# A change to a kernel

A Trainium2 kernel in Tile. Each change is traced through the code before it is run; then its result is given, and at the end why.

## The inputs

From the reference program:

~~~python
D_MODEL = 1024
BATCH = 1
SEQ = 2048
DEPTH = 2
GRID_W = 64
CTX_LEN = 256
N_EVEN = (DEPTH + 1) // 2
N_ODD = DEPTH // 2
S5_WIDTH = D_MODEL // 2
S5_GROUP = 16
S5_GROUPS = S5_WIDTH // S5_GROUP
S5_STATE = 64
SGU_WIDTH = D_MODEL // 2
SGU_HEADS = 8
SGU_HEAD_DIM = SGU_WIDTH // SGU_HEADS
CHUNK = 128
EVEN_IN = 2 * S5_WIDTH + 3 * SGU_WIDTH
EVEN_SPLITS = [S5_WIDTH, 2 * S5_WIDTH, 2 * S5_WIDTH + SGU_WIDTH, 2 * S5_WIDTH + 2 * SGU_WIDTH]
EVEN_OUT = S5_WIDTH + SGU_WIDTH
CONV_WIDTH = D_MODEL
CONV_K = 31
ODD_IN = 3 * CONV_WIDTH
DN_ALPHA = (2 * DEPTH) ** 0.25
DN_BETA = (8 * DEPTH) ** -0.25
LN_EPS = 1e-5
kernel_name = "hybrid_s5_sgu_conformer_prefix_dit"
_first_inputs = setup_inputs
_narrow_inputs = setup_inputs
~~~

The reference program's inputs, by name, type and shape:

~~~text
x: float32 [1, 2048, 1024]
c: float32 [1, 1024]
ctx: float32 [1, 256, 1024]
c_ctx: float32 [1024]
mod_w: float32 [2, 1024, 3072]
mod_b: float32 [2, 3072]
norm_g: float32 [2, 1024]
norm_b: float32 [2, 1024]
ev_w_in: float32 [1, 1024, 2560]
ev_w_out: float32 [1, 1024, 1024]
s5_lam_re: float32 [1, 2, 32, 64]
s5_lam_im: float32 [1, 2, 32, 64]
s5_log_dt: float32 [1, 2, 32]
s5_b_re: float32 [1, 2, 32, 64, 16]
s5_b_im: float32 [1, 2, 32, 64, 16]
s5_c_re: float32 [1, 2, 32, 16, 64]
s5_c_im: float32 [1, 2, 32, 16, 64]
s5_d: float32 [1, 512]
glu_w: float32 [1, 512, 512]
glu_b: float32 [1, 512]
sgu_ln_g: float32 [1, 512]
sgu_ln_b: float32 [1, 512]
sgu_w: float32 [1, 8, 128, 128]
sgu_b: float32 [1, 8, 128]
od_w_in: float32 [1, 1024, 3072]
od_w_out: float32 [1, 1024, 1024]
dw_w: float32 [1, 31, 1024]
dw_b: float32 [1, 1024]
conv_ln_g: float32 [1, 1024]
conv_ln_b: float32 [1, 1024]
~~~

## The kernel

This version passes the check below. Parts that the changes do not touch are left out, as marked.

~~~python
from contextlib import ExitStack
import numpy as np
import concourse.bass as bass
import concourse.tile as tile
from concourse import mybir
from concourse._compat import with_exitstack
from concourse.masks import make_identity
F32 = mybir.dt.float32
F32R = mybir.dt.float32r
BF16 = mybir.dt.bfloat16
# ... lines 11 to 16 stand in the diff
EPS = 1e-5
NG, NH = 32, 16
L, NCC, NCL = 16, 16, 128
NS = NCC + NCL
COLS = {}
# ... lines 22 to 28 left out
def tile_hybrid_block(ctx: ExitStack, tc: tile.TileContext, A, out):
    nc = tc.nc
    V, S, G, T = nc.vector, nc.scalar, nc.gpsimd, nc.tensor
# ... lines 32 to 35 left out
    const = ctx.enter_context(tc.tile_pool(name="const", bufs=1))
    dram = ctx.enter_context(tc.tile_pool(name="dram", bufs=1, space=DRAM))
    psp = ctx.enter_context(tc.tile_pool(name="psp", bufs=1, space=PSUM))
    work = ctx.enter_context(tc.tile_pool(name="work", bufs=1))
    rp = ctx.enter_context(tc.tile_pool(name="rp", bufs=1, side="right"))
    def ps_mm():
        return psp.tile([128, 512], F32, tag="mm", name="mm", bufs=4)
    def ps_tr():
        return psp.tile([128, 512], F32, tag="tr", name="tr", bufs=4)
    NSL = 24
    def slot(shape=None, dt=F32, name="s4"):
        return rp.tile(shape or [128, 1024], dt, tag="s4", name=name, bufs=NSL)
    def ev(shape=None, dt=F32):
        return rp.tile(shape or [128, 512], dt, tag="ev", name="ev", bufs=6)
    def row(name, shape=None):
        return rp.tile(shape or [128, 1024], F32, tag="row", name=name, bufs=2)
    cb_d = [dram.tile([128, 4, 512], F32, name=f"cb_d{i}") for i in range(4)]
    za_d = [dram.tile([128, 4, 512], F32, name=f"za_d{i}") for i in range(4)]
    pc_d = dram.tile([128, 2 * NG * 16], F32, name="pc_d")
# ... lines 55 to 70 left out
    def split(t, hi, lo, eng):
        S.copy(hi, t)
        eng.tensor_tensor(lo, t, f(hi), op=ALU.subtract)
    def split_new(t, eng, shape=None, sl=None):
        hi, lo = ((sl or slot)(shape, F32R, name=n) for n in ("hi", "lo"))
        split(t, hi, lo, eng)
        return hi, lo
    def stats(pieces):
        st = work.tile([128, 2, 6], F32, tag="bst", name="bst", bufs=4)
        for i, p in enumerate(pieces):
            V.bn_stats(st[:, i, :], p)
        return rstd(st, len(pieces))
    def rstd(st, n):
        mv = work.tile([128, 2], F32, tag="mv", name="mv", bufs=4)
        V.bn_aggr(mv, st[:, :n, :])
        r = work.tile([128, 1], F32, tag="rstd", name="rstd", bufs=4)
        G.tensor_scalar(r, mv[:, 1:2], EPS, None, op0=ALU.add)
        G.tensor_tensor(r, r, mhalf, op=ALU.pow)
        return mv[:, 0:1], r
    def passes(ps, wh, wl, hh, hl, k, nk):
        T.matmul(ps, wh, hh, start=(k == 0), stop=False)
        T.matmul(ps, wh, hl, start=False, stop=False)
        T.matmul(ps, wl, hh, start=False, stop=(k == nk - 1))
    units = []
    def unit(main, pre=(), post=()):
        units.append((main, pre, post))
    def run_units(lead=8, lag=4):
        n = len(units)
        done = set()
        for i in range(n):
            for j in range(i, min(n, i + lead + 1)):
                for q, (ld, fn) in enumerate(units[j][1]):
                    if j - ld <= i and (j, q) not in done:
                        done.add((j, q))
# ... lines 105 to 110 left out
        for i in range(n, n + lag):
            for j in range(max(0, i - lag), n):
                for lg, fn in units[j][2]:
                    if j + lg == i:
                        fn()
# ... lines 116 to 122 stand in the diff
        def split(self):
            self.hi, self.lo = split_new(self.raw, self.eng)
        def pre(self, lead_load=3, lead_split=1):
            return [(lead_load, self.load), (lead_split, self.split)]
    def prod(w, h, nb, mid=None):
        ps = ps_mm()
        for k in range(8):
            m = slice(k * 128, (k + 1) * 128)
            passes(ps, w.hi[:, m], w.lo[:, m], h[nb][k][0], h[nb][k][1], k, 8)
# ... lines 132 to 134 left out
    s5p = tc.tile_pool(name="s5p", bufs=1)
    s5 = s5p.__enter__()
    early = s5.tile([128, 8, 1024], F32, tag="uav", name="early")
    def u9(name, shape=None, dt=F32):
        return s5.tile(shape or [128, 8, 2, NS], dt, tag="u", name=name, bufs=4)
# ... lines 140 to 143 left out
    for n in ("c", "cc"):
        load(sc[n][:1], A[n])
    for n in ("c", "cc"):
        for i in range(2):
            m = slice(i * 512, (i + 1) * 512)
            ps = ps_tr()
            T.matmul(ps, ones, sc[n][:1, m], start=True, stop=True)
            fn = lambda n=n, m=m, ps=ps: S.activation(sc[n][:, m], ps, AF.Silu)
            cc_silu.append(fn) if n == "cc" else fn()
    mwt = {}
    def gemv_load(layer, t):
        mwt[layer, t] = early[:, t % 8 * 2 + t // 8] if layer == 0 and t < 16 and t % 8 < 4 else slot(name="mw")
        load(mwt[layer, t], A["mwT"][layer, t * 128:(t + 1) * 128, :])
    def gemv_mul(layer, t, who):
        o = mcol[:, layer * 24 + t:layer * 24 + t + 1] if who == "c" else ccol[:, t:t + 1]
        b = col(f"mb{layer}", t)
        jk = s5.tile([128, 1024], BF16, tag="jk", name="jk", bufs=1)
        V.scalar_tensor_tensor(jk, mwt[layer, t], 1.0, sc[who], op0=ALU.mult, op1=ALU.mult, accum_out=o)
# ... lines 162 to 165 left out
    class H:
# ... lines 167 to 172 left out
        def high(self, q):
# ... lines 174 to 177 left out
            hi, lo = (slot([128, 2, 512], F32R, name=n) for n in ("hi", "lo"))
# ... lines 179 to 182 left out
        def low(self, q, eng):
            hi, lo = self.hl[q]
            eng.tensor_tensor(lo, self.raw[q], f(hi), op=ALU.subtract)
        def high_one(self, k):
# ... lines 187 to 190 left out
            hi, lo = (t[:, e] for t in self.hl[q])
# ... lines 192 to 194 left out
        def low_one(self, k, eng):
            q, e = divmod(k, 2)
            hi, lo = self.t[k]
            eng.tensor_tensor(lo, self.raw[q][:, e], f(hi), op=ALU.subtract)
# ... lines 199 to 248 left out
    LP = s5.tile([128, 2, 5, NG], F32, name="LP")
    LA = s5.tile([128, 2, 2, NG], F32, name="LA")
# ... lines 251 to 260 left out
        for ri, sh in ((1, 0.0), (0, 0.25)):
# ... lines 262 to 273 left out
        for ri in range(2):
            S.activation(LP[:, ri, 0], LP[:, ri, 0], AF.Sin)
    def s5_powers():
        for ri in range(2):
# ... lines 278 to 285 left out
    def s5_tables():
        PN = slot([128, 2, NG, 16], name="PN")
        G.memset(PN[:, 0, :, 0:1], 1.0)
        G.memset(PN[:, 1, :, 0:1], 0.0)
        for ri in range(2):
            S.copy(PN[:, ri, :, 1], LP[:, ri, 0])
        pk["w"] = ptw = slot(name="ptw")
        for i in range(1, 4):
# ... lines 294 to 296 left out
            pr, pi = (PN[:, ri, :, :n] for ri in range(2))
            t3 = ptw[:, :NG * n].rearrange("p (g n) -> p g n", g=NG)
            orr, oi = (PN[:, ri, :, n:2 * n] for ri in range(2))
            V.tensor_tensor(orr, pr, a, op=ALU.mult)
            V.tensor_tensor(t3, pi, b, op=ALU.mult)
            V.tensor_tensor(orr, orr, t3, op=ALU.subtract)
            V.tensor_tensor(oi, pr, b, op=ALU.mult)
            V.tensor_tensor(t3, pi, a, op=ALU.mult)
            V.tensor_tensor(oi, oi, t3, op=ALU.add)
        pk["n"] = PN
    def s5_order():
        PN = pk["n"]
        PC = slot([128, 2, NG, 16], name="PC")
        pk["B"] = PB = row("PB", [128, 2, NG, 16])
        for ri in range(2):
            S.copy(PC[:64, ri, :, 0:15], PN[:64, ri, :, 1:16])
            S.copy(PC[:64, ri, :, 15], LP[:64, ri, 4])
            S.copy(PC[64:, ri, :, 1:16], PN[64:, ri, :, 15:0:-1])
            S.copy(PC[64:, ri, :, 0], LP[64:, ri, 4])
            for J in range(2):
                o = PB[:, ri, :, J * 8:J * 8 + 8]
                G.tensor_copy(o[:64], PN[:64, ri, :, 8 - J * 8:16 - J * 8])
                G.tensor_copy(o[64:, :, ::-1], PN[64:, ri, :, J * 8:J * 8 + 8])
        store(pc_d, PC.rearrange("p a g k -> p (a g k)"))
    def s5_bbar():
        ni = LP[:, 1, 0]
        V.tensor_scalar(nr, LP[:, 0, 0], -1.0, None, op0=ALU.add)
        V.tensor_tensor(fr, nr, lre, op=ALU.mult)
        V.tensor_tensor(x0, ni, lim, op=ALU.mult)
        V.tensor_tensor(fr, fr, x0, op=ALU.add)
        V.tensor_tensor(fr, fr, den, op=ALU.mult)
        V.tensor_tensor(fi, ni, lre, op=ALU.mult)
        V.tensor_tensor(x0, nr, lim, op=ALU.mult)
        V.tensor_tensor(fi, fi, x0, op=ALU.subtract)
        V.tensor_tensor(fi, fi, den, op=ALU.mult)
        bq = [t[:, i * 512:(i + 1) * 512].rearrange("p (g h) -> p g h", g=NG)
              for t in (pk["w"], slot(name="bq")) for i in range(2)]
        bc = lambda t: t.unsqueeze(2).to_broadcast([128, NG, NH])
        for i, (b, fx) in enumerate(((0, fr), (1, fi), (1, fr), (0, fi))):
            V.tensor_tensor(bq[i], BB[:, b], bc(fx), op=ALU.mult)
# ... lines 337 to 345 stand in the diff
    w0t = {}
# ... lines 347 to 357 stand in the diff
            gemv_load(0, 8 + 2 * q + e)
            if q == 0:
                if e == 0:
                    w0t[q] = slot([128, 2, 512], name="w0")
                    for b in range(2):
                        h[b].raw[q] = slot([128, 2, 512], name="hx")
                load(w0t[q][:, e], A["w0"][e * 128:(e + 1) * 128, :])
                for b in range(2):
                    load(h[b].raw[q][:, e], A["xT"][e * 128:(e + 1) * 128, b * 512:(b + 1) * 512])
            elif e == 0:
                h[0].load(q)
                w0_load(q)
# ... lines 370 to 378 stand in the diff
    s5_angles()
    hB = [H(2), H(3)]
    hC = [H(0), H(1)]
    ccq = []
# ... lines 383 to 386 left out
    def put_ua(ps, ct, c0, n=512, eng=S):
        (S.copy if eng is S else V.tensor_copy)(UA[:, ct, c0:c0 + n], ps[:, :n])
    gemv_mul(0, 0, "c")
    gemv_mul(0, 8, "c")
    for k in range(8):
# ... lines 392 to 394 left out
        if k == 4:
            load(BB.rearrange("p a g h -> p (a g h)"), A["s5"][:, 3 * NG:3 * NG + 1024])
# ... lines 397 to 406 left out
        if k == 0:
            h[0].low_one(k, V)
        if k < 7:
            gemv_mul(0, k + 1, "c")
        if k:
# ... lines 412 to 440 stand in the diff
    def hc_load(q):
        hx[q] = slot([128, 4, 256], name="hc")
        load(hx[q], A["ctxT"][q * 512:(q + 1) * 512, :].rearrange("(k p) n -> p k n", p=128))
    def hc_split(q):
        x = hx[q]
        hi, lo = (slot([128, 4, 256], F32R, name=n) for n in ("hi", "lo"))
        for k in range(4):
# ... lines 448 to 460 stand in the diff
        for q in range(5):
# ... lines 462 to 474 stand in the diff
        return main
    U = [None] * 4
    zc, zx = {}, {}
    def z_lat(ct):
        zc[ct] = [slot([128, 4, 2, 8, NH], name="Z") for _ in range(2)]
        for q in range(4):
            ps = ps_tr()
            J, j0 = divmod(q * 4, 8)
            for i in range(4):
                T.transpose(ps[:, (3 - i) * 128:(4 - i) * 128], UA[:, ct, 256 + q * 4 + i::L], ident)
            for gh in range(2):
                o, i_ = zc[ct][gh][:, :, J, 4 - j0:8 - j0, :], ps.rearrange("c (j g h) -> c g j h", j=4, g=8)[:, gh * 4:gh * 4 + 4]
                S.copy(o, i_) if gh else V.tensor_copy(o, i_)
    def u_lat(ct):
        U[ct] = u9("U")
        for g2 in range(4):
            ps = ps_tr()
            for gi in range(2):
                gl = g2 * 2 + gi
                for J in range(2):
                    T.transpose(ps[:, (gi * 2 + J) * 128:(gi * 2 + J + 1) * 128],
                                zc[ct][gl // 4][:, gl % 4, J].rearrange("c j h -> c (j h)"), ident)
            g = g2 * 2
            o, i_ = U[ct][:, g:g + 2, :, NCC:], ps.rearrange("p (g J c) -> p g J c", g=2, J=2)
            S.copy(o, i_) if g2 % 2 else V.tensor_copy(o, i_)
    def z_ctx(ct):
        zx[ct] = [slot([16, 4, 2, 8, NH], name="Z") for _ in range(2)]
        for q in range(4):
            ps = ps_tr()
            J, j0 = divmod(q * 4, 8)
            for i in range(4):
                T.transpose(ps[:16, (3 - i) * 128:(4 - i) * 128], UA[:, ct, q * 4 + i:256:L], ident)
            for gh in range(2):
                o, i_ = zx[ct][gh][:, :, J, 4 - j0:8 - j0, :], ps[:16].rearrange("c (j g h) -> c g j h", j=4, g=8)[:, gh * 4:gh * 4 + 4]
                S.copy(o, i_) if gh else V.tensor_copy(o, i_)
    def u_ctx(ct):
        ps = ps_tr()
        for gl in range(8):
            for J in range(2):
                T.transpose(ps[:, (gl * 2 + J) * 16:(gl * 2 + J + 1) * 16],
                            zx[ct][gl // 4][:, gl % 4, J].rearrange("c j h -> c (j h)"), ident[:16, :16])
        V.tensor_copy(U[ct][:, :, :, :NCC],
# ... lines 517 to 519 left out
    for ct in range(4):
# ... lines 521 to 523 left out
    for ct in range(4):
        mid = {}
        if ct:
            mid = {1: [run(z_lat, ct - 1)], 3: [run(z_ctx, ct - 1)], 5: [run(u_lat, ct - 1)], 7: [run(u_ctx, ct - 1)]}
        unit(b_ua(ct, 1, mid), h_pre(hB, 1, 2, 1) if ct == 0 else [])
# ... lines 529 to 535 stand in the diff
        t1 = ev().rearrange("p (g j h) -> p g j h", g=2, j=16)
        sh = [128, 2, 16, 16]
        pr, pi = (pk["B"][:, i, g0:g0 + 2, :].unsqueeze(3).to_broadcast(sh) for i in range(2))
        br, bi = (BB[:, i, g0:g0 + 2, None, :].to_broadcast(sh) for i in range(2))
        re, im = x[:, 0], x[:, 1]
        E.tensor_tensor(re, pr, br, op=ALU.mult)
        E.tensor_tensor(t1, pi, bi, op=ALU.mult)
        E.tensor_tensor(re, re, t1, op=ALU.subtract)
        E.tensor_tensor(im, pr, bi, op=ALU.mult)
        E.tensor_tensor(t1, pi, br, op=ALU.mult)
        E.tensor_tensor(im, im, t1, op=ALU.add)
    vbl = {}
    def v_tr(b):
        for gi in range(2):
            ps = ps_tr()
            for J in range(2):
                for ri in range(2):
                    i = J * 2 + ri
                    T.transpose(ps[:, i * 128:(i + 1) * 128],
                                blt[b][:, ri, gi, J * 8:(J + 1) * 8].rearrange("p j h -> p (j h)"), ident)
            vbl[b * 2 + gi] = bl = ev()
# ... lines 557 to 563 stand in the diff
            bl = vbl.pop(g)
            pv = ps_mm()
            pv3 = pv[:, :2 * NS].rearrange("p (r s) -> p r s", r=2)
            for ri in range(2):
# ... lines 568 to 579 stand in the diff
            s = step[0]
# ... lines 581 to 592 stand in the diff
        sw["w"] = wsT = row("wsT", [128, 8, 128])
        load(wsT, A["wsT"])
        sgb = ev()
        load(sgb, A["sgb"].to_broadcast([128, 512]))
        for hd in range(8):
            load(bsb[(hd % 2) * 64:(hd % 2) * 64 + 64, hd // 2, :], A["bs"][hd:hd + 1].to_broadcast([64, 128]))
        for ct in range(4):
            ps = ps_tr()
            for e in range(2):
                hd = ct * 2 + e
                T.matmul(ps[e * 64:e * 64 + 64, :128], sgb[:, hd * 64:hd * 64 + 64], wsT[:, hd, :], start=True, stop=True)
            V.tensor_tensor(bsb[:, ct], bsb[:, ct], ps[:, :128], op=ALU.add)
    rest = [(0, t) for t in range(16, 24)] + [(1, t) for t in range(24)]
    cnt = [0]
    def gemv_pre():
        cnt[0] += 1
        if not rest or cnt[0] % 3 == 0:
            return []
        a = rest.pop(0)
# ... lines 612 to 618 stand in the diff
                def main(w=w, nb=nb, z=z, i=i):
                    mid = more[i] if more else {}
                    for fn in mid.get(-1, ()):
                        fn()
                    ps = prod(w, h, nb, mid)
# ... lines 624 to 631 left out
    def rest_units(hf, h, first=()):
# ... lines 633 to 635 left out
        def alloc():
            for nb in range(2):
                gv[nb] = u9("gv", [128, 4, 512])
        def alloc2():
            for nb in range(2):
                sg[nb] = u9("sg", [128, 4, 512])
        for base, dst in ((8, gv), (4, sg)):
            ws = [W(A["w1"][base + ct]) for ct in range(4)]
# ... lines 644 to 694 left out
        for ct, nb in END if hf else PLAIN:
# ... lines 696 to 719 left out
    for i, n in zip(range(2, 8), (3, 3, 3, 3, 2, 2)):
        at = ((-1, 2, 5), (2, 5, 7)) if n == 3 else ((-1, 4), (4, 7))
# ... lines 722 to 730 left out
    for i, ct in ((3, 0), (4, 1), (5, 2), (7, 3)):
        hook(i, 7, u_store, ct)
    yv = {}
    def y_consts():
        yv["PC"] = row("PC", [128, 2, NG, 16])
        load(yv["PC"].rearrange("p a g k -> p (a g k)"), pc_d)
        yv["scc"] = row("scc", [128, 2, NG, NH])
        load(yv["scc"].rearrange("p a g h -> p (a g h)"), A["s5"][:, 3 * NG + 1024:])
        yv["dd"] = s5.tile([16, NG], F32, name="dd")
        load(yv["dd"], A["dd"])
    def y_signs():
        V.tensor_scalar(yv["scc"][:, 1], yv["scc"][:, 1], -1.0, None, op0=ALU.mult)
    Ub, cl, t1s, bps, Ms, Hys = {}, {}, {}, {}, {}, {}
    def y_u(b):
        ct, o = b // 2, (b % 2) * 4
        Ub[b] = slot([128, 4, 2, NCL], name="U")
        load(Ub[b], u_d[ct].rearrange("p (g J s) -> p g J s", g=8, J=2)[:, o:o + 4, :, NCC:])
    def tab_parts(b):
        g0 = b * 4
        sh = [128, 4, 16, NH]
        pr, pi = (yv["PC"][:, i, g0:g0 + 4, :].unsqueeze(3).to_broadcast(sh) for i in range(2))
        c_r, c_n = (yv["scc"][:, i, g0:g0 + 4, None, :].to_broadcast(sh) for i in range(2))
        return pr, pi, c_r, c_n
    clr = {}
# ... lines 755 to 761 stand in the diff
            eng.tensor_tensor(lo[:, :, :16], raw, f(hi)[:, :, :16], op=ALU.subtract)
            eng.tensor_tensor(lo[:, :, 16], yv["scc"][:, ri, g], f(hi)[:, :, 16], op=ALU.subtract)
    def tab_a(b):
# ... lines 765 to 771 stand in the diff
    bpt = []
    def bp_zero():
        for _ in range(2):
            bpt.append([ev([128, 4, 2, 48], F32R) for _ in range(2)])
            for t in bpt[-1]:
                G.tensor_scalar(t.rearrange("p g r e -> p (g r e)").rearrange("p (a b) -> p a b", a=3),
                                ident[:, None, :].to_broadcast([128, 3, 128]), 0.0, None, op0=ALU.mult)
    def bp_fill(b):
        bps[b] = bpt[b % 2]
        for d in range(2):
            pd = slice(d * 64, d * 64 + 64)
# ... lines 783 to 789 stand in the diff
        cn = slot([128, 4, 16, NH], name="cn")
        V.tensor_tensor(cn, pr, c_n, op=ALU.mult)
        V.tensor_tensor(t1, pi, c_r, op=ALU.mult)
        V.tensor_tensor(cn, cn, t1, op=ALU.subtract)
        clr[b].append(cn)
    def y_k(b, g2):
        kt = slot([16, 2, 31, NH], name="kt")
        M = Ms[b, g2] = slot([128, 2, 384], name="M")
        for e in range(2):
            gi = g2 * 2 + e
            ps = ps_tr()
            for ri in range(2):
                passes(ps[:48, :272], *(t[:, gi, ri, :] for t in bps[b]),
                       *(t[:, ri, gi].rearrange("p e h -> p (e h)") for t in cl[b]), ri, 2)
            p3 = ps[:, :272].rearrange("p (e h) -> p e h", e=17)
            S.copy(kt[:, e, 16:31], p3[:16, 0:15])
            S.copy(kt[:, e, 0:15], p3[32:48, 1:16])
            k0 = kt[:, e, 15]
            V.scalar_tensor_tensor(k0, ident[:16, :16], yv["dd"][:, b * 4 + gi:b * 4 + gi + 1], p3[:16, 16],
                                   op0=ALU.mult, op1=ALU.add)
            V.tensor_tensor(k0, k0, p3[32:48, 16], op=ALU.add)
# ... lines 811 to 813 left out
    def y_h(b):
        VS = state["V"]
        Hy = slot([128, 4, 2, NCL], name="Hy")
        gs = slice(b * 4, b * 4 + 4)
        S.copy(Hy[:64].rearrange("p g r c -> p c r g"), VS[:64, NCC - 1:NS - 1, :, gs])
# ... lines 819 to 825 stand in the diff
    def y_state(b, g2):
        ps = yps[b, g2] = ps_mm()
        for e in range(2):
            gi = g2 * 2 + e
            for ri in range(2):
                hh, hl = (t[:, gi, ri, :] for t in Hys[b])
                ch, cw = (t[:, ri, gi, :16].rearrange("p e h -> p (e h)") for t in cl[b])
                passes(ps[:, e * 256:(e + 1) * 256], hh, hl, ch, cw, ri + 2 * e, 5)
    def y_direct(b, g2):
        ct, o = b // 2, (b % 2) * 4
        if ct not in Yc:
            Yc[ct] = [slot([128, 8, 8, NH], name="Yc") for _ in range(2)]
        ps, M = yps.pop((b, g2)), Ms.pop((b, g2))
        for e in range(2):
            gi = g2 * 2 + e
            y = ps[:, e * 256:(e + 1) * 256]
            T.matmul(y, Ub[b][:, gi, 0, :], M[:, e, 128:384], start=False, stop=False)
            T.matmul(y, Ub[b][:, gi, 1, :], M[:, e, 0:256], start=False, stop=(e == 1))
        gl = o + g2 * 2
        for ih in range(2):
            S.copy(Yc[ct][ih][:, :, gl:gl + 2, :].rearrange("c i g h -> c g i h"),
                   ps.rearrange("c (g i h) -> c g i h", g=2, i=16)[:, :, ih * 8:(ih + 1) * 8])
    ups = {}
    def unchunk(ct, ih, nbs=(2, 3, 0, 1)):
# ... lines 850 to 852 left out
        for i4 in (2 * ih, 2 * ih + 1):
            ps = ups[ct, i4] = ps_tr()
            for e in range(4):
                i = i4 * 4 + e
                T.transpose(ps[:, e * 128:(e + 1) * 128], Yc[ct][ih][:, i % 8].rearrange("c g h -> c (g h)"), ident)
# ... lines 858 to 861 left out
        for nb in nbs:
            S.activation(yg[nb][ct // 2][:, ct % 2].rearrange("p (c i) -> p i c", i=16)[:, i4 * 4:i4 * 4 + 4],
                         p3[:, :, nb * 32:(nb + 1) * 32], AF.Gelu_apprx_tanh)
    hooks0 = [{} for _ in range(8)]
# ... lines 866 to 887 left out
    za_units(1, hB, hooks)
    rest_units(1, hB)
    rest_units(0, hC, (h_pre(hC, 0, 2, 2), h_pre(hC, 1, 2, 2)))
    za_units(0, hC, hooks0)
    run_units()
    def gate_rows(layer):
        g = slot(name="gate") if layer else row("gate")
        for q in range(2):
            ps = ps_tr()
            for e in range(4):
                t = q * 4 + e
                o = layer * 24 + 16 + t
                T.matmul(ps[:, e * 128:(e + 1) * 128], mcol[:, o:o + 1].to_broadcast([128, 128]), ident,
                         start=True, stop=True)
            S.copy(g[:, q * 512:(q + 1) * 512], ps)
        return g
    gb1 = work.tile([128, 2, 8], F32, name="gb1")
    def gb1_prep():
        o0, b0 = COLS["ng0"][0], COLS["nb0"][0]
        V.tensor_tensor(gb1[:, 0], cols[:, o0:o0 + 8], mcol[:, 32:40], op=ALU.mult)
        V.tensor_tensor(gb1[:, 1], cols[:, b0:b0 + 8], mcol[:, 32:40], op=ALU.mult)
        V.tensor_tensor(gb1[:, 1], gb1[:, 1], mcol[:, 24:32], op=ALU.add)
    gw, gwr, yhl = {}, {}, {}
    def gw_load(q):
# ... lines 912 to 918 stand in the diff
        q, e = divmod(k, 2)
        if e == 0:
            yhl[nb, q] = [slot([128, 2, 512], F32R, name=n) for n in ("yh", "yl")]
        hi, lo = (t[:, e] for t in yhl[nb, q])
        split(yg[nb][q][:, e], hi, lo, eng)
        yk[nb, k] = (hi, lo)
    def glu_mm(nb, ps, ks=range(4)):
        for k in ks:
            for ct in range(4):
                m = slice(ct * 128, (ct + 1) * 128)
                passes(ps[ct], gw[k][0][:, m], gw[k][1][:, m], *yk[nb, k], k, 4)
        return ps
    yk = {}
    for b in range(8):
        if b == 7:
            gw_split(1)
            for k in range(2):
                y_split(2, k, V)
# ... lines 937 to 980 left out
    class WO:
        def __init__(self, src, gate, alloc, raw):
            self.src, self.gate, self.alloc, self.raw, self.x, self.hl = src, gate, alloc, raw, {}, {}
        def load(self, k):
            self.x[k] = self.raw(name="wo")
            load(self.x[k], self.src[k * 128:(k + 1) * 128, :])
        def mul(self, k):
            V.tensor_tensor(self.x[k], self.x[k], self.gate, op=ALU.mult)
        def high_low(self, k, eng):
            self.hl[k] = split_new(self.x.pop(k), eng, None, self.alloc)
        def split(self, k, eng):
            self.mul(k)
            self.high_low(k, eng)
        def __getitem__(self, k):
            return self.hl[k]
    def out_half(ps, c, wo, n2, ks=range(8), cols=(0, 512)):
        n = slice(n2 * 512 + cols[0], n2 * 512 + cols[1])
        ps = ps[:, cols[0]:cols[1]]
        for k in ks:
            T.matmul(ps, c[0][:, k], wo[k][0][:, n], start=(k == 0), stop=False)
            T.matmul(ps, c[0][:, k], wo[k][1][:, n], start=False, stop=False)
            T.matmul(ps, c[1][:, k], wo[k][0][:, n], start=False, stop=(k == 7))
    wo = WO(A["wo0"], gate0, slot2, slot2)
    zat = {}
    def glu_load(nb):
        zat[nb] = [slot([128, 2, 512], name="za") for _ in range(2)]
# ... lines 1007 to 1009 left out
        for ct in range(4):
# ... lines 1011 to 1017 left out
    xt, cbt, cat = {}, {}, {}
    def x_load(i):
        tt = order[i]
        xt[i] = slot2(name="x")
        load(xt[i], A["x"][tt * 128:(tt + 1) * 128, :])
    def cb_load(i):
# ... lines 1024 to 1030 stand in the diff
        for k, w, src, eng in ((4, 4, cbt.pop(i), eng), (0, 2, yg[nb][0][:, :, n], V), (2, 2, yg[nb][1][:, :, n], V)):
            split(src, hi[:, k:k + w], lo[:, k:k + w], eng)
    def resid(i, n2, ps):
        n = slice(n2 * 512, (n2 + 1) * 512)
        x = xt[i]
        V.scalar_tensor_tensor(x[:, n], x[:, n], ALPHA, ps, op0=ALU.mult, op1=ALU.add)
    def norm(i):
        x = xt[i]
        mu, rs = stats([x[:, :512], x[:, 512:]])
# ... lines 1040 to 1047 stand in the diff
        h1 = slot([128, 8, 128], name="h1")
        for q in range(2):
            ps = ps_tr()
            for e in range(4):
                k = q * 4 + e
                T.transpose(ps[:, e * 128:(e + 1) * 128], x[:, k * 128:(k + 1) * 128], ident)
# ... lines 1054 to 1060 stand in the diff
        return h1
    class H1:
        def __init__(self, blk):
            self.blk, self.raw, self.t = blk, {}, {}
        def load(self, q):
            self.raw[q] = slot([128, 4, 2, 128], name="hx")
            load(self.raw[q], h1_d[self.blk][:, :, 2 * q:2 * q + 2])
        def split(self, q, eng):
            hi, lo = split_new(self.raw.pop(q), eng, [128, 4, 2, 128])
            for e in range(2):
                self.t[2 * q + e] = (hi[:, :, e], lo[:, :, e])
        def __getitem__(self, k):
            return self.t[k]
    hh = {1: [H1(2), H1(3)], 0: [H1(0), H1(1)], 2: [H1(2), H1(3)]}
    w_first = W(A["w2"][12], V), W(A["w2"][4], V)
    for k in range(4):
        wo.load(k)
    glu_load(2)
    for i in range(2):
        x_load(i)
        cb_load(i)
    ps = glu_mm(2, glu_ps, (3,))
# ... lines 1083 to 1089 stand in the diff
    for i in range(2):
        cat_tile(i)
    glu_load(3)
    for i in (2, 3):
        x_load(i)
# ... lines 1095 to 1106 stand in the diff
    for t, r in ((ag, 0), (ab, 2)):
        load(t, A["rows"][r:r + 1].to_broadcast([128, 1024]))
        S.activation(t, t, AF.Identity, scale=ALPHA)
    ps = [[ps_mm() for _ in range(2)] for _ in range(2)]
    for k in range(8):
        for i in range(2):
            for n2 in range(2):
                out_half(ps[i][n2], cat[i], wo, n2, [k])
    cat_tile(2)
# ... lines 1116 to 1120 left out
    for i in range(2):
        xas.append(norm_xa(i))
    for i in range(2, 16):
        if i + 2 < 16:
            x_load(i + 2)
            cb_load(i + 2)
# ... lines 1127 to 1133 stand in the diff
        if i == 15:
            for w in w_first:
                w.split()
        if i in (5, 6, 9, 10):
# ... lines 1138 to 1144 stand in the diff
        resid(i, 0, pa)
        pb = ps_mm()
        out_half(pb, cat[i], wo, 1)
        if i == 2:
            h1s.append((1, ev_tail(1)))
# ... lines 1150 to 1153 left out
        for j, xa in enumerate(xas):
            store(xa_d[order[i - len(xas) + j]], xa)
        norm(i)
        xas = [norm_xa(i)]
        cat.pop(i)
        if i in (6, 10):
            ps = glu_mm(nb, [ps_tr() for _ in range(4)])
            glu_ew(nb, ps)
        if i == 12:
            for q in range(4):
# ... lines 1164 to 1170 stand in the diff
    store(xa_d[order[15]], xas[0])
    e2p.__exit__(None, None, None)
    yp = ctx.enter_context(tc.tile_pool(name="yp", bufs=1))
    yc = yp.tile([128, 4, 2048], F32, name="yc")
    yr = {0: [yp.tile([128, 4, 1024], F32, name="yr0")]}
    rt = work.tile([128, 4, 31], F32, name="rt")
    load(rt, A["rt"])
    def slot3(shape=None, dt=F32, name="s4"):
        return yp.tile(shape or [128, 1024], dt, tag="s4", name=name, bufs=6)
    def cy(name, shape):
        return yp.tile(shape, F32, tag="cy", name=name, bufs=2)
    class W1(W):
        def pre(self):
            return [(3, self.load), (2, self.split)]
        def load(self):
            self.raw = row("w")
            load(self.raw, self.src)
        def split(self):
            self.hi, self.lo = split_new(self.raw, self.eng, None, slot3)
    taps, taps2 = [], []
    def yr_of(hf, ct):
        if hf == 0:
            return yr[0][0][:, ct]
        if hf not in yr:
            yr[1] = [cy("yr1", [128, 2, 1024]) for _ in range(2)]
        return yr[1][ct // 2][:, ct % 2]
    FAR = (0, 1, 2, 3, 27, 28, 29, 30)
    def rowconv(ct, hf, src):
        y = yr_of(hf, ct)
        S.activation(y, src, AF.Identity, scale=rt[:, ct, 15:16], bias=col("dwb", ct))
        y3 = y.rearrange("p (r w) -> p r w", w=64)
        s3 = src.rearrange("p (r w) -> p r w", w=64)
        def near(k):
            s = k - 15
            a, b = max(0, -s), 64 - max(0, s)
            V.scalar_tensor_tensor(y3[:, :, a:b], s3[:, :, a + s:b + s], rt[:, ct, k:k + 1], y3[:, :, a:b],
                                   op0=ALU.mult, op1=ALU.add)
# ... lines 1208 to 1244 left out
        ps = cps[ct]
# ... lines 1246 to 1258 left out
    def add(w, h, nb, ep, pre=(), post=()):
# ... lines 1260 to 1263 left out
    def gated(ct, h, dst, done=None, ws=None):
# ... lines 1265 to 1277 left out
        for nb in range(2):
# ... lines 1279 to 1285 left out
        for nb in range(2):
# ... lines 1287 to 1313 left out
        for ct in range(4):
# ... lines 1315 to 1328 left out
    for ct in range(4):
# ... lines 1330 to 1347 left out
    for ct in range(4):
# ... lines 1349 to 1368 left out
        for ct in range(4):
            T.transpose(pr[:, ct * 128:(ct + 1) * 128], yr_of(hf, ct)[:, m], ident)
        for ct in range(4):
# ... lines 1372 to 1382 left out
        ps = ps_tr()
# ... lines 1384 to 1397 left out
    def gate_z(tt):
# ... lines 1399 to 1402 left out
        hi, lo = cs[tt] = [slot([128, 8, 128], F32R, name=n) for n in ("chi", "clo")]
        S.copy(hi, t)
        for q, eng in ((0, V), (1, G)):
# ... lines 1406 to 1418 left out
        S.activation(x, x, AF.Identity, scale=rs, bias=nm)
# ... lines 1420 to 1425 left out
        ps = [ps, ps_mm()]
        out_half(ps[0], cs[tt], wo, 1, cols=(0, 256))
# ... lines 1428 to 1440 left out
        for eng, m in pieces:
# ... lines 1442 to 1448 left out
        for eng, m in pieces:
# ... lines 1450 to 1475 left out
    wo = wo1["w"]
# ... lines 1477 to 1483 left out
    ps = [[ps_mm() for _ in range(2)] for _ in range(2)]
# ... lines 1485 to 1562 left out
    ct = i["dw_w"][0][::-1, 512:].T
# ... lines 1564 to 1578 left out
~~~

## The check

Each version is built for the chip and then run in the instruction-level simulator with its race detector on. The run must end, and the outputs must be finite and agree with the reference within bounds. A version can fail by a data race, a semaphore race, a deadlock, NaN or inf, wrong values, a read of memory that it has not written, or a refusal by the build. The simulator fills memory that was never written with NaN and refuses most reads of bytes that still belong to an earlier tile. Tile gives a tile its slot at its first write; tiles of one tag take their slots in the order in which the code first writes them, while other ready work may be reordered; a deadlock over slots is found when the kernel is built.

## Change 1, to the kernel above

~~~diff
--- before.py
+++ after.py
@@ -11,6 +11,7 @@
 I32 = mybir.dt.int32
 AF = mybir.ActivationFunctionType
 ALU = mybir.AluOpType
+AX = mybir.AxisListType
 PSUM = bass.MemoryType.PSUM
 DRAM = bass.MemoryType.DRAM
 ALPHA = float(np.float32(4.0 ** 0.25))
@@ -116,7 +117,7 @@
         units.clear()
     class W:
         def __init__(self, src, eng=None):
-            self.src, self.eng = src, eng or G
+            self.src, self.eng = src, eng or V
         def load(self):
             self.raw = slot(name="w")
             load(self.raw, self.src)
@@ -337,9 +338,9 @@
         V.tensor_tensor(BB[:, 0], bq[0], bq[1], op=ALU.subtract)
         V.tensor_tensor(BB[:, 1], bq[2], bq[3], op=ALU.add)
         for ri in range(2):
-            S.copy(LA[:, 0, ri, :], LP[:, 0, 4])
+            S.copy(LA[:, ri, ri, :], LP[:, 0, 4])
         V.tensor_scalar(LA[:, 1, 0, :], LP[:, 1, 4], -1.0, None, op0=ALU.mult)
-        S.copy(LA[:, 1, 1, :], LP[:, 1, 4])
+        S.copy(LA[:, 0, 1, :], LP[:, 1, 4])
     h = [H(0), H(1)]
     wave = [(ct, nb) for nb in range(2) for ct in range(4)]
     wps = [ps_mm() for _ in range(4)] + [ps_tr() for _ in range(4)]
@@ -347,11 +348,11 @@
     def w0_load(q):
         w0t[q] = slot([128, 2, 512], name="w0")
         load(w0t[q], A["w0"][q * 256:(q + 1) * 256, :].rearrange("(a p) m -> p a m", p=128))
-    w0 = [u9("w0", [128, 2, 8, 128], F32R) for _ in range(4)]
+    w0q = [u9("w0", [128, 2, 2, 512], F32R) for _ in range(4)]
+    def w0(ct, e, k):
+        return w0q[k // 2][:, e, k % 2, ct * 128:(ct + 1) * 128]
     def w0_split(q):
-        for ct in range(4):
-            hi, lo = (w0[ct][:, e, 2 * q:2 * q + 2] for e in range(2))
-            split(w0t[q][:, :, ct * 128:(ct + 1) * 128], hi, lo, G)
+        split(w0t[q], w0q[q][:, 0], w0q[q][:, 1], V)
     def start_loads(q):
         for e in range(2):
             gemv_load(0, 2 * q + e)
@@ -370,9 +371,7 @@
                 h[1].load(q)
     def w0_split1(k):
         q, e = divmod(k, 2)
-        for ct in range(4):
-            hi, lo = (w0[ct][:, p, k] for p in range(2))
-            split(w0t[q][:, e, ct * 128:(ct + 1) * 128], hi, lo, G)
+        split(w0t[q][:, e], w0q[q][:, 0, e], w0q[q][:, 1, e], V)
     start_loads(0)
     load(s5t, A["s5"][:, :3 * NG])
     start_loads(1)
@@ -412,29 +411,29 @@
             h[0].low_one(k, V)
         if k < 7:
             gemv_mul(0, k + 9, "c")
-        h[1].low_one(k, G)
+        h[1].low_one(k, V)
         if k > 4:
             hB[0].high(k - 5)
         if k > 5:
-            hB[0].low(k - 6, V if k % 2 else G)
+            hB[0].low(k - 6, V)
         if k > 2:
             cc_mul(2 if k < 7 else 0)
         if k > 2 and k < 7:
             hB[0].load(k - 3)
         later.run(8 if k else 0)
         for b in range(2):
-            group = [(w0[ct], ps) for (ct, nb), ps in zip(wave, wps) if nb == b]
-            for w, ps in group:
-                T.matmul(ps, w[:, 0, k], h[b][k][0], start=(k == 0), stop=False)
-                T.matmul(ps, w[:, 1, k], h[b][k][0], start=False, stop=False)
-            for w, ps in group:
-                T.matmul(ps, w[:, 0, k], h[b][k][1], start=False, stop=(k == 7))
+            group = [(ct, ps) for (ct, nb), ps in zip(wave, wps) if nb == b]
+            for ct, ps in group:
+                T.matmul(ps, w0(ct, 0, k), h[b][k][0], start=(k == 0), stop=False)
+                T.matmul(ps, w0(ct, 1, k), h[b][k][0], start=False, stop=False)
+            for ct, ps in group:
+                T.matmul(ps, w0(ct, 0, k), h[b][k][1], start=False, stop=(k == 7))
     UA = s5.tile([128, 4, 2304], F32, tag="uav", name="UA")
     for i, ((ct, nb), ps) in enumerate(zip(wave, wps)):
         put_ua(ps, ct, 256 + nb * 512, eng=(S, V)[i % 2])
         if i == 1:
             hB[0].high(3)
-            hB[0].low(2, G)
+            hB[0].low(2, V)
         if i == 3:
             hB[0].low(3, V)
     hx, hc = {}, []
@@ -448,13 +447,13 @@
             kk = 4 * q + k
             for o in (hi, x):
                 S.activation(o[:, k], x[:, k], AF.Identity, scale=ccol[:, 8 + kk:9 + kk], bias=ccol[:, kk:kk + 1])
-        (V if q else G).tensor_tensor(lo, x, f(hi), op=ALU.subtract)
+        V.tensor_tensor(lo, x, f(hi), op=ALU.subtract)
         hc.extend((hi[:, k], lo[:, k]) for k in range(4))
     def ctx_main():
         for ct in range(4):
             ps = ps_tr()
             for k in range(8):
-                passes(ps[:, :256], w0[ct][:, 0, k], w0[ct][:, 1, k], hc[k][0], hc[k][1], k, 8)
+                passes(ps[:, :256], w0(ct, 0, k), w0(ct, 1, k), hc[k][0], hc[k][1], k, 8)
             put_ua(ps, ct, 0, 256)
     def h_pre(h, nb, l0, l1):
         r = [(l0, lambda q=q: h[nb].load(q)) for q in range(4)]
@@ -462,13 +461,13 @@
             if q < 4:
                 r.append((l1, lambda q=q: h[nb].high(q)))
             if q:
-                r.append((l1, lambda q=q: h[nb].low(q - 1, V if q % 2 else G)))
+                r.append((l1, lambda q=q: h[nb].low(q - 1, V)))
         return r
     def b_ua(ct, nb, mid=None):
         def main():
             ps = ps_mm()
             for k in range(8):
-                passes(ps, w0[ct][:, 0, k], w0[ct][:, 1, k], hB[nb][k][0], hB[nb][k][1], k, 8)
+                passes(ps, w0(ct, 0, k), w0(ct, 1, k), hB[nb][k][0], hB[nb][k][1], k, 8)
                 for fn in (mid or {}).get(k, ()):
                     fn()
             put_ua(ps, ct, 256 + 1024 + nb * 512)
@@ -529,7 +528,7 @@
     state = {}
     blt = {}
     def b_table(b):
-        E = G if b % 3 == 2 else V
+        E = V
         g0 = b * 2
         x = slot([128, 2, 2, 16, 16], name="bl")
         blt[b] = x
@@ -557,7 +556,7 @@
             S.copy(bl, ps)
     def v_mm(b):
         if "V" not in state:
-            state["V"] = s5.tile([128, NS, 2, NG], F32, tag="uav", name="VS")
+            state["V"] = s5.tile([128, NS + 2, 2, NG], F32, tag="uav", name="VS")
         VS = state["V"]
         for gi in range(2):
             g = b * 2 + gi
@@ -568,12 +567,12 @@
                 for J in range(2):
                     i = J * 2 + ri
                     T.matmul(pv3[:, ri], bl[:, i * 128:(i + 1) * 128], U[g // 8][:, g % 8, J, :], start=(J == 0), stop=(J == 1))
-            S.copy(VS[:64, :, :, g].rearrange("p s r -> p r s"), pv3[:64])
-            V.tensor_copy(VS[64:, :NCC, :, g].rearrange("p s r -> p r s"), pv3[64:, :, NCC - 1::-1])
-            V.tensor_copy(VS[64:, NCC:, :, g].rearrange("p s r -> p r s"), pv3[64:, :, NS - 1:NCC - 1:-1])
+            S.copy(VS[:64, 2:, :, g].rearrange("p s r -> p r s"), pv3[:64])
+            V.tensor_copy(VS[64:, 2:NCC + 2, :, g].rearrange("p s r -> p r s"), pv3[64:, :, NCC - 1::-1])
+            V.tensor_copy(VS[64:, NCC + 2:, :, g].rearrange("p s r -> p r s"), pv3[64:, :, NS - 1:NCC - 1:-1])
     def u_store(ct):
         store(u_d[ct], U[ct].rearrange("p g J s -> p (g J s)"))
-    step = [1]
+    step = [0]
     def scan(n):
         VS = state["V"]
         for _ in range(n):
@@ -581,12 +580,11 @@
             if s >= NS:
                 return
             step[0] += 1
-            ta = s5.tile([128, 2, NG], F32, tag="ta", name="ta", bufs=2)
-            tb = s5.tile([128, 2, NG], F32, tag="tb", name="tb", bufs=2)
-            V.tensor_tensor(ta, VS[:, s - 1], LA[:, 0], op=ALU.mult)
-            V.tensor_tensor(tb, VS[:, s - 1, ::-1, :], LA[:, 1], op=ALU.mult)
-            V.tensor_tensor(ta, ta, VS[:, s], op=ALU.add)
-            V.tensor_tensor(VS[:, s], ta, tb, op=ALU.add)
+            if s == 0:
+                V.tensor_copy(VS[:, 0], VS[:, 2])
+                continue
+            V.tensor_tensor(VS[:, s:s + 2], VS[:, s - 1].unsqueeze(2).to_broadcast([128, 2, 2, NG]), LA, op=ALU.mult)
+            V.tensor_reduce(VS[:, s], VS[:, s:s + 3].rearrange("p k r g -> p r g k"), axis=AX.X, op=ALU.add)
     bsb = s5.tile([128, 4, 128], F32, name="bsb")
     sw = {}
     def sgu_consts():
@@ -612,7 +610,7 @@
         return [(1, lambda: gemv_load(*a)), (0, lambda: gemv_mul(*a, "c"))]
     def za_units(hf, h, more=None, first=()):
         for ct in range(4):
-            w = W(A["w1"][ct], V if more is hooks0 and ct > 1 else G)
+            w = W(A["w1"][ct])
             for nb in range(2):
                 i = ct * 2 + nb
                 z = {}
@@ -755,7 +753,7 @@
     def cl_split(b):
         cl[b] = [u9(n, [128, 2, 4, 17, NH], F32R) for n in ("clh", "cll")]
         g = slice(b * 4, b * 4 + 4)
-        for ri, (raw, eng) in enumerate(zip(clr.pop(b), (V, G))):
+        for ri, (raw, eng) in enumerate(zip(clr.pop(b), (V, V))):
             hi, lo = (t[:, ri] for t in cl[b])
             S.copy(hi[:, :, :16], raw)
             S.copy(hi[:, :, 16], yv["scc"][:, ri, g])
@@ -765,7 +763,7 @@
         t1s[b] = t1 = slot([128, 4, 16, NH], name="t1")
         pr, pi, c_r, c_n = tab_parts(b)
         cr = slot([128, 4, 16, NH], name="cr")
-        G.tensor_tensor(t1, pi, c_n, op=ALU.mult)
+        V.tensor_tensor(t1, pi, c_n, op=ALU.mult)
         V.tensor_tensor(cr, pr, c_r, op=ALU.mult)
         V.tensor_tensor(cr, cr, t1, op=ALU.add)
         clr[b] = [cr]
@@ -783,7 +781,7 @@
             src = BB[pd, :, b * 4:b * 4 + 4, :]
             h, l = (t[pd, :, :, d * 32:d * 32 + 16].rearrange("p g r h -> p r g h") for t in bps[b])
             S.copy(h, src)
-            G.tensor_tensor(l, src, f(h), op=ALU.subtract)
+            V.tensor_tensor(l, src, f(h), op=ALU.subtract)
     def tab_b(b):
         t1 = t1s.pop(b)
         pr, pi, c_r, c_n = tab_parts(b)
@@ -819,7 +817,7 @@
         V.tensor_copy(Hy[64:].rearrange("p g r c -> p c r g"), VS[64:, NS - 2:NCC - 2:-1, :, gs])
         Hys[b] = Hy
     def h_split(b):
-        Hys[b] = split_new(Hys[b], G, [128, 4, 2, NCL])
+        Hys[b] = split_new(Hys[b], V, [128, 4, 2, NCL])
     yg = [[None, None] for _ in range(4)]
     Yc = {}
     yps = {}
@@ -912,7 +910,7 @@
         gwr[q] = slot([128, 2, 512], name="gw")
         load(gwr[q], A["glu_w"][q * 256:(q + 1) * 256, :].rearrange("(k p) m -> p k m", p=128))
     def gw_split(q):
-        hi, lo = split_new(gwr.pop(q), V if q else G, [128, 2, 512])
+        hi, lo = split_new(gwr.pop(q), V, [128, 2, 512])
         for e in range(2):
             gw[2 * q + e] = (hi[:, e], lo[:, e])
     def y_split(nb, k, eng):
@@ -1024,7 +1022,7 @@
         nb, t = divmod(order[i], 4)
         cbt[i] = ev([128, 4, 128])
         load(cbt[i], cb_d[nb][:, :, t * 128:(t + 1) * 128])
-    def cat_tile(i, eng=G):
+    def cat_tile(i, eng=V):
         nb, t = divmod(order[i], 4)
         hi, lo = cat[i] = [slot([128, 8, 128], F32R, name=n) for n in ("chi", "clo")]
         n = slice(t * 128, (t + 1) * 128)
@@ -1040,8 +1038,8 @@
         V.tensor_scalar(x, x, mu, rs, op0=ALU.subtract, op1=ALU.mult)
     def norm_xa(i):
         xa = slot(name="xa")
-        G.tensor_tensor(xa, xt[i], ag, op=ALU.mult)
-        G.tensor_tensor(xa, xa, ab, op=ALU.add)
+        V.tensor_tensor(xa, xt[i], ag, op=ALU.mult)
+        V.tensor_tensor(xa, xa, ab, op=ALU.add)
         return xa
     def ev_tail(i):
         tt, x = order[i], xt.pop(i)
@@ -1054,7 +1052,7 @@
             for e in range(4):
                 k = q * 4 + e
                 p = ps[:, e * 128:(e + 1) * 128]
-                if e % 2:
+                if e < 3:
                     S.activation(h1[:, k], p, AF.Identity, scale=gb1[:, 0, k:k + 1], bias=gb1[:, 1, k:k + 1])
                 else:
                     V.tensor_scalar(h1[:, k], p, gb1[:, 0, k:k + 1], gb1[:, 1, k:k + 1], op0=ALU.mult, op1=ALU.add)
@@ -1083,7 +1081,7 @@
     wo.split(0, V)
     wo.load(4)
     for k in range(4):
-        y_split(3, k, G)
+        y_split(3, k, V)
     wo.split(1, V)
     wo.load(5)
     glu_ew(2, ps)
@@ -1095,12 +1093,12 @@
         cb_load(i)
     ps = glu_mm(3, [ps_tr() for _ in range(4)])
     for k in range(2, 4):
-        wo.split(k, G)
+        wo.split(k, V)
         wo.load(k + 4)
     for k in (4, 6):
         for e in range(2):
             wo.mul(k + e)
-        for e, eng in enumerate((V, G)):
+        for e, eng in enumerate((V, V)):
             wo.high_low(k + e, eng)
     glu_ew(3, ps)
     ag, ab = row("ag"), row("ab")
@@ -1127,7 +1125,7 @@
         pa = ps_mm()
         out_half(pa, cat[i], wo, 0)
         if i + 1 < 16:
-            cat_tile(i + 1, V if i == 2 else G)
+            cat_tile(i + 1)
         if i == 14:
             for w in w_first:
                 w.load()
@@ -1138,7 +1136,7 @@
             j = 2 * ((i - 1) % 4)
             nb = order[i + 3 - j // 2] // 4
             for k in (j, j + 1):
-                y_split(nb, k, V if k % 2 else G)
+                y_split(nb, k, V)
             if j:
                 glu_load(nb)
         h1s = [(j, ev_tail(j)) for j in ((0,) if i == 2 else (i - 1,))]
@@ -1164,7 +1162,7 @@
                 hh[1][0].load(q)
         if i in (13, 14):
             for q in range(2):
-                hh[1][0].split(i * 2 - 26 + q, V if q else G)
+                hh[1][0].split(i * 2 - 26 + q, V)
         if i == 15:
             for q in range(4):
                 hh[1][1].load(q)
~~~

### Trace

1. Hunks in order.
 - An `AX` alias is added, and `W` now defaults to V.
 - `LA` is re-indexed: the real part goes to [0,0] and [1,1], the imaginary part to [0,1].
 - `w0[ct]` tiles become `w0q[q]` tiles (tag "u", 4 bufs) with an accessor `w0(ct, e, k)`. The splits move to V and all matmul reads are rewritten.
 - `low`, context, `h_pre` and `b_table` operations move from G to V.
 - `VS` grows to NS+2 rows (tag "uav") and its fills shift by 2.
 - `step` starts at 0. `ta`/`tb` go, replaced by one product and one `tensor_reduce`.
 - `za_units`, `cl_split`, `tab_a`, `bp_fill`, `h_split`, `gw_split`, `cat_tile`, `norm_xa`, `y_split` and the `wo` and `hh` splits move to V.
 - `ev_tail` gives three of four evacuations to S.

2. Space for "uav". `early` is 8·1024·4 = 32768 B. `UA` is 4·2304·4 = 36864 B. `VS` was 144·64·4 = 36864 B and becomes 146·256 = 37376 B, so the slot grows by 512 B. The removed `ta` and `tb` held 4 buffers of 64·4 = 256 B, 1024 B in total. The pool does not grow.

3. Coefficients. The new product is out[k,r,g] = VS[s-1,k,g]·LA[k,r,g], because `unsqueeze(2)` turns [128,2,32] into [128,2,1,32] and the broadcast repeats over r. LA[0,0]=ar, LA[1,0]=-ai, LA[0,1]=ai, LA[1,1]=ar. The sum over k gives r=0: re·ar − im·ai, and r=1: re·ai + im·ar. All four entries are written before use, and the complex product is right.

4. Scan trips.
 - Input j now lies in row j+2.
 - s=0: row 0 takes row 2, which is input 0.
 - s=1: products go to rows 1 and 2. Row 1 was never written but is not read first, and row 2 is already consumed. The reduce reads rows 1, 2 and 3, row 3 being input 1.
 - s=70: reads state 69 and writes rows 70 and 71, the latter holding spent input 69. It reduces with row 72, input 70.
 - s=143: writes rows 143 and 144 and reduces rows 143 to 145, the last of 146.
 No unconsumed input is overwritten, and no access leaves the tile.

5. Does the reduce harm itself in place? The output is VS[s,r,g] and the input view is "p r g k" with k innermost. Element (r,g) is produced after its three reads, and the only input byte it replaces is its own k=0. The product writes rows s and s+1 and reads s−1, with no overlap. `tensor_reduce` along the free axis is legal on V per the Trainium skill (VectorE: DVE Perf Modes), and all is fp32. The same page warns that the DRAIN does not make same-engine read-after-write safe. Here each dependence goes through a Tile-tracked `VS` access, so Tile emits the wait.

6. Fill shapes. `VS[:64, 2:]` has 144 rows against `pv3[:64]`. `VS[64:, 2:18]` has 16 against `NCC-1::-1`. `VS[64:, 18:]` has 128 against `NS-1:NCC-1:-1`. They match. `y_h` reads rows 15 to 142 for both halves, and those are states at unshifted positions.

7. Does starting at 0 lose a step? One call is now spent on the copy. N calls finish state N−1 instead of N. `y_h` needs up to state 142, so at least 143 calls must have been made. Full scanning used 143 calls before (1 to 143), and that count still reaches 142. The call counts stand in lines left out, so a total of exactly 142 cannot be excluded, though nothing printed points to it.

8. `w0q` indexing. Each tile has 2·2·512·4 = 8192 B, the same as before, and `U` at 9216 B sets the slot. `w0t[q]` is [128,2,512], matching `w0q[q][:, 0]` and `[:, 1]`. `w0_split1(1)`: q=0, e=1 writes `w0q[0][:,0,1]` and `[:,1,1]`. `w0(2,0,1)` reads `w0q[0][:,0,1,256:384]`. For k=7, `w0q[3][:,e,1]` was written by q=3's split. The values agree with the old tiles.

9. Lifetimes under tag "u" changed. Formerly `w0[0]` ended with ct=0. Now `w0q[0]` is read at k=0,1 of every ct, last in `b_ua(3, 1)`. `U[0] = u9("U")` is first written by `u_lat(0)`, hooked at k=5 of `b_ua(1, 1)`, which is earlier in code. Can this close a cycle?
 - The U[0] copies wait for `w0q[0]`.
 - Their four `ps_tr` banks stay held, so `u_ctx(0)`, `z_lat(1)` and the later transposes wait.
 - The freeing matmuls in `b_ua(2, 1)` and `b_ua(3, 1)` need `w0q`, `hB[1]` (split before ct=0) and an "mm" bank.
 - `b_ua(0..3, 1)` take exactly four "mm" tiles of 4 bufs, with no other "mm" tile among them. Earlier ones are freed by `put_ua`, which needs no "tr" bank.
 None of them depends on a blocked tile, and Tile may issue ready work past blocked work.

10. Do later U tiles close a cycle? U[1], U[2] and U[3] need `w0q[1..3]`, released at k=3, 5 and 7 of `b_ua(3, 1)`, on the same independent chain. The matmuls interleaved with transposes use other banks. The mid hooks are only code order, not data dependences. This costs a stall, and the cycle does not form.

11. G-to-V moves. Every moved op is fp32/fp32r, reading and writing SBUF, with its operands on the same partitions. `bp_fill` uses `pd` for `src` and for `h`, so both inputs start in one quadrant. `b_table` keeps its `ev` scratch. The order of first writes per tag is unchanged, since only engine names change. `norm_xa` on V writes new `xa` tiles as before.

12. `ev_tail`: k elements e=0,1,2 go to S and e=3 to V, and both formulas are scale·x+bias. They read one PSUM bank, where the Trainium skill (PSUM — Partial Sum Buffer) says two engines collide. Tile's same-bank tracking serializes these engines, so the changed split adds no unordered pair.

13. Forecast. The riskiest new access is the early first write of `U[0]` over a `w0q` slot that later matmuls still need. The four "mm" banks and the already split `hB[1]` let those matmuls run. The in-place scan is closed by the row arithmetic of step 4. Residual risk lies in the unseen scan counts and in how far the builder reorders. A pass is expected.

Verdict before the run: it passes the check (chance of passing: 80 in 100).

### Result

The version deadlocked.

~~~text
DeadlockException: Deadlock detected!
Tile U_1165 (needed by I-1171, InstTensorCopy from kernel.py::498) is waiting for a slot of tag 'u' of pool 's5p' (bufs=4); all of that tag's slots are held by w0_159, w0_160, w0_161, w0_162.
Tile tr_1196 (needed by I-1197, InstMatmult from kernel.py::513) is waiting for a slot of tag 'tr' (without tag= or offset=, a tile's tag is its name) of pool 'psp' (bufs=4); all of that tag's slots are held by tr_1166, tr_1172, tr_1178, tr_1184.
If the tiles on a line above must be live at the same time, raise bufs= for their tag or give some of them another tag.
  line 1573, in kernel: with tile.TileContext(nc) as tc:
~~~

## Trying a fix

The message has `U_1165` waiting for tag "u", whose 4 slots `w0_159` to `w0_162` hold. These are the four `w0q` tiles: `w0(ct, e, k)` makes every `ct` read all of them, so `w0q[0]` is last read at k=1 of `b_ua(3, 1)` and `w0q[3]` at k=7. `u_lat(0)` is hooked at k=5 of `b_ua(1, 1)`; its four banks `tr_1166` to `tr_1184` cannot empty into `U`, and `tr_1196`, likely of `u_ctx(0)`, stalls TensorE. The build evidently does not issue the freeing matmuls past that stall, as step 9 had assumed. The `w0q` layout set this off. The repair must put all w0 reads before the first U write. More 9216 B slots cost space; regrouping the hooks keeps the layout. `U[1]` and `U[2]` have the same slip.

~~~diff
--- before.py
+++ after.py
@@ -523,6 +523,6 @@
     for ct in range(4):
         mid = {}
-        if ct:
-            mid = {1: [run(z_lat, ct - 1)], 3: [run(z_ctx, ct - 1)], 5: [run(u_lat, ct - 1)], 7: [run(u_ctx, ct - 1)]}
+        if ct == 3:
+            mid = {7: [run(fn, c) for c in range(3) for fn in (z_lat, z_ctx, u_lat, u_ctx)]}
         unit(b_ua(ct, 1, mid), h_pre(hB, 1, 2, 1) if ct == 0 else [])
     state = {}
~~~

At k=7 of `b_ua(3, 1)` the hooks run after that step's `passes`, so every w0 read precedes the first write of `U[0]`. Moving the z steps too keeps at most four Z tiles of tag "s4" live, as `z_lat(2)` and `z_ctx(2)` already needed in this unit. No space is added. What remains is left-out code that might expect earlier U tiles, and a second fault behind the deadlock, such as the unseen scan counts. Chance of passing: 77 in 100.

The patched version stopped with an error in the simulator.

~~~text
RuntimeError: an output partially overlaps an input of the same instruction, and the engine reads and writes as it goes rather than reading the whole input first, so it would read bytes it has already written. Use disjoint tensors, an exact alias, or a layout whose writes trail its reads.
~~~

### A second try, on top of the first

The first try's deadlock is gone: the build now ends, and the simulator shows a second fault that it hid. The message names no line. It refuses an output that partially overlaps an input, and recounting the changed instructions leaves one: `V.tensor_reduce(VS[:, s], VS[:, s:s + 3]...)`, whose output row s is also its k=0 input. The product reads row s-1 and writes s and s+1; the copy at s=0 uses rows 0 and 2; the moved operations use separate tiles or exact aliases. Step 5 argued that each write trails its reads, but the check does not accept this form. The repair needs disjoint rows: products in s+1 and s+2, input s in s+3, the sum in s. One more row in `VS`, 256 B, keeps the two-instruction scan without a scratch tile.

~~~diff
--- before.py
+++ after.py
@@ -557,5 +557,5 @@
     def v_mm(b):
         if "V" not in state:
-            state["V"] = s5.tile([128, NS + 2, 2, NG], F32, tag="uav", name="VS")
+            state["V"] = s5.tile([128, NS + 3, 2, NG], F32, tag="uav", name="VS")
         VS = state["V"]
         for gi in range(2):
@@ -568,7 +568,7 @@
                     i = J * 2 + ri
                     T.matmul(pv3[:, ri], bl[:, i * 128:(i + 1) * 128], U[g // 8][:, g % 8, J, :], start=(J == 0), stop=(J == 1))
-            S.copy(VS[:64, 2:, :, g].rearrange("p s r -> p r s"), pv3[:64])
-            V.tensor_copy(VS[64:, 2:NCC + 2, :, g].rearrange("p s r -> p r s"), pv3[64:, :, NCC - 1::-1])
-            V.tensor_copy(VS[64:, NCC + 2:, :, g].rearrange("p s r -> p r s"), pv3[64:, :, NS - 1:NCC - 1:-1])
+            S.copy(VS[:64, 3:, :, g].rearrange("p s r -> p r s"), pv3[:64])
+            V.tensor_copy(VS[64:, 3:NCC + 3, :, g].rearrange("p s r -> p r s"), pv3[64:, :, NCC - 1::-1])
+            V.tensor_copy(VS[64:, NCC + 3:, :, g].rearrange("p s r -> p r s"), pv3[64:, :, NS - 1:NCC - 1:-1])
     def u_store(ct):
         store(u_d[ct], U[ct].rearrange("p g J s -> p (g J s)"))
@@ -582,8 +582,8 @@
             step[0] += 1
             if s == 0:
-                V.tensor_copy(VS[:, 0], VS[:, 2])
+                V.tensor_copy(VS[:, 0], VS[:, 3])
                 continue
-            V.tensor_tensor(VS[:, s:s + 2], VS[:, s - 1].unsqueeze(2).to_broadcast([128, 2, 2, NG]), LA, op=ALU.mult)
-            V.tensor_reduce(VS[:, s], VS[:, s:s + 3].rearrange("p k r g -> p r g k"), axis=AX.X, op=ALU.add)
+            V.tensor_tensor(VS[:, s + 1:s + 3], VS[:, s - 1].unsqueeze(2).to_broadcast([128, 2, 2, NG]), LA, op=ALU.mult)
+            V.tensor_reduce(VS[:, s], VS[:, s + 1:s + 4].rearrange("p k r g -> p r g k"), axis=AX.X, op=ALU.add)
     bsb = s5.tile([128, 4, 128], F32, name="bsb")
     sw = {}
~~~

The reduce now reads rows s+1 to s+3 and writes row s, so nothing overlaps. At s=1 the products replace row 3, input 0, already copied; at s=143 the reduce ends in row 146, the last of 147. States keep their rows for `y_h`. The slot becomes 37632 B, 768 B above the original, under the 1024 B freed with `ta` and `tb`. The unseen scan counts and any later fault remain the risk. Chance of passing: 82 in 100.

The patched version passed the check.

The run confirms both repairs together for the check. The first repair, run alone, ended the deadlock; the patched version was not run on a chip. The patch cures the deadlock and makes the reduce's rows disjoint. It gives up interleaving the first three z/u groups with the `b_ua` matmuls. "must put all w0 reads before the first U write" is too strong: each `U[ct]` needs only `w0q[ct]`'s last read before it. So "`U[1]` and `U[2]` have the same slip" holds for `U[1]` alone: `w0q[2]` is last read by the `passes` at k=5 of `b_ua(3, 1)`, and `u_lat(2)` was hooked just after them. Moving the z steps as well is not for this order: it keeps at most four Z tiles of tag "s4" live. The runs do not show that the old reduce would give a wrong value on a chip; they show that the check refuses it. Remarks on left-out code were guesses.

## Why change 1 failed

The deadlock comes from the message's own rule together with the stall on TensorE: a new tile waits until a holder of its tag is released, and here the build does not issue the freeing matmuls past the stalled transpose. With the old tiles, read as `w0[ct][:, 0, k]`, `w0[0]` ended with `b_ua(0, 1)`, before `u_lat(0)`, and each later pair kept the same order.

The second fault was hidden because a deadlock stops the build before simulation. Its rule is from the simulator's error: an output may be disjoint from an input or alias it exactly, or its writes must trail its reads in a form that the check accepts. The old scan kept to it: `ta` was updated under an exact alias, and the sum into `VS[:, s]` read only `ta` and `tb`.

On a chip. The build stops while the instructions are being ordered, so no program exists and nothing reaches a chip.

The trace in hindsight. Step 9 found the early first write of `U[0]` and the held "tr" banks, then set them aside with "Tile may issue ready work past blocked work". Nothing printed promises that TensorE matmuls coded after a blocked transpose will be issued ahead of it. Data independence and four "mm" tiles were taken as sufficient. Step 10 called the same wait, which `U[1]` has too, a stall, and step 13 ranked the place as riskiest but kept the assumption. The slot counts and release points in steps 9 and 10 recount correctly.

Step 5 saw that the output replaces the k=0 input. Its element order is sound by the view's arithmetic, but it did not ask whether the simulator accepts a partial overlap in a reduce. Step 13 called the in-place scan closed by the row arithmetic of step 4, which does not settle an overlap within one instruction. The coefficients in step 3 and the row counts in step 4 hold.

To carry over. When a change re-slices tiles that share a tag with later tiles, compare each old tile's last reader with the new tile's first write in code order. If the reader comes later on an engine that issues its instructions in the order written (`tc.manual_schedule`) and whose earlier instruction can block on a full tag, do not count on reordering to free the slot. Also keep an instruction's output disjoint from its inputs or an exact alias of one, or use a layout whose writes trail its reads in a form that the check is known to accept.
